# A change to a kernel

A Trainium2 kernel in raw Bass. Each change is traced through the code before it is run; then its result is given, and at the end why.

## The inputs

From the reference program:

~~~python
D_MODEL = 1024
BATCH = 1
SEQ = 512
DEPTH = 1
GRID_W = 64
CTX_LEN = 256
EPS = 1e-6
NA_HEADS = 8
HEAD_DIM = 64
NA_WIDTH = NA_HEADS * HEAD_DIM
NA_ROWS = 8
NA_COLS = 16
ROPE_THETA = 10000.0
SSD_HEADS = 8
SSD_HEAD_DIM = 64
SSD_WIDTH = SSD_HEADS * SSD_HEAD_DIM
SSD_GROUPS = 2
SSD_STATE = 128
SSD_CONV = 3
SSD_CHUNK = 128
GN = SSD_GROUPS * SSD_STATE
XBC_WIDTH = SSD_WIDTH + 2 * GN
MIX_WIDTH = NA_WIDTH + SSD_WIDTH
IN_WIDTH = 3 * NA_WIDTH + SSD_WIDTH + XBC_WIDTH + 2 * SSD_HEADS
D_FF = 2816
FFN_CONV = 3
N_MIXERS = 2
ATT_Q_HEADS = 16
ATT_KV_HEADS = 4
ATT_GROUP = ATT_Q_HEADS // ATT_KV_HEADS
ATT_HEAD_DIM = 64
WINDOW = 128
ATT_BLOCK = 128
REL_BUCKETS = 32
REL_MAX_DIST = 128
RET_HEADS = 4
RET_QK_DIM = D_MODEL // RET_HEADS
RET_V_DIM = 2 * RET_QK_DIM
RET_CHUNK = 128
ROPE_BASE = 10000.0
FFN_HIDDEN = -(-8 * D_MODEL // (3 * 256)) * 256
_drawn_inputs = setup_inputs
def setup_inputs(seed=0):
    out = dict(first_inputs(seed))
    for name, value in second_inputs(seed + 1).items():
        if name != "x":
            out[name + "_2"] = value
    return out
def setup_inputs(seed=0):
    import zlib
    import numpy as np
    out = dict(_drawn_inputs(seed))
    spreads = {}
    factors = {'ctx': 17.372,
     'rpb': 7.085,
     'ssd_conv_b': 8.0,
     'ssd_d': 8.0,
     'ffn_conv_b': 8.0,
     'att_sink_2': 8.0,
     'mix_norm_pre_2': 4.493,
     'mix_norm_post_2': 3.291,
     'ffn_norm_pre_2': 3.019,
     'ffn_norm_post_2': 4.415,
     'c_ctx': 5.075}
    for name, (base, spread) in spreads.items():
        noise = np.random.default_rng([zlib.crc32(name.encode()), seed]).standard_normal(out[name].shape)
        drawn = base * np.exp(spread * noise) if base else spread * noise
        out[name] = __import__('jax').numpy.asarray(drawn.astype(out[name].dtype))
    for name, factor in factors.items():
        out[name] = (out[name] * factor).astype(out[name].dtype)
    return out
~~~

## The kernel

This version passes the check below. Parts that the changes do not touch are left out, as marked.

~~~python
from contextlib import ExitStack
import concourse.bass as bass
import numpy as np
from concourse import mybir
ALU = mybir.AluOpType
ACT = mybir.ActivationFunctionType
F32 = mybir.dt.float32
F32R = mybir.dt.float32r
AX_X = mybir.AxisListType.X
P = 128
D = 1024
DC = D // P
S = 512
CTX = 256
ROWS = 8
EPS = 1e-6
NA_HEADS = 8
# ... lines 18 to 20 left out
FC = FF // P
QH = 16
BUCKETS, MAX_DIST, WINDOW = 32, 128, 128
NEG = -1e30
# ... lines 25 to 31 stand in the diff
def used_after(b):
    return 2 * (b + 1) + 5 * sevens_before(b + 1)
# ... lines 34 to 45 left out
WT = 48
# ... lines 47 to 61 left out
A_KT, A_KCT, A_X, A_XST, A_BT, A_CT, A_COS, A_SIN, A_TMP = 10752, 12800, 13824, 17920, 19968, 20992, 22016, 22528, 23040
# ... lines 63 to 65 left out
A_HIN, A_XW, A_STATE, A_XDT, A_CS, A_CB, A_ROWS, A_ROWSEL = 2048, [23040, 24576], 1024, 0, 10240, 14336, 15360, 17408
A_XR, A_HID, A_ROW2, A_T, A_SQ = 0, 4096, 15360, 21504, 23552
# ... lines 68 to 74 stand in the diff
    def __call__(self, ins):
        self.n += 1
        ins.then_inc(self.sem, 1)
        self.eng.wait_ge(self.sem, self.n + self.turn)
    def loop(self, i, per):
        self.turn, self.per, self.at = i * per, per, self.n
    def end(self, turns):
        assert self.n - self.at == self.per, (self.n - self.at, self.per)
        self.n, self.turn = self.at + self.per * turns, 0
def build(nc, T):
    es = ExitStack()
    with es:
        def sb(name, shape, dt=F32):
            return es.enter_context(nc.sbuf_tensor(name, shape, dt))
        def sem(name):
            return es.enter_context(nc.semaphore(name))
        ps = [es.enter_context(nc.psum_tensor(f"bank{i}", [P, 512], F32)) for i in range(8)]
# ... lines 92 to 94 left out
        h_hi = sb("h_hi", [P, DC, S], F32R)
        h_lo = sb("h_lo", [P, DC, S], F32R)
        ada = sb("ada_ring", [P, 2 * BLK])
# ... lines 98 to 118 left out
        def A(at, *dims):
            return view(arena, at, *dims)
        def par_(name, rows=P):
            return par[0:rows, PCOL[name][0]:PCOL[name][0] + PCOL[name][1]]
# ... lines 123 to 126 left out
        fconv = par_("fconv").rearrange("p (t n) -> p t n", t=4)
        wdt_parts = view(wdt_hl, 0, DC, 32)
        silu_c, mod1, gain1 = view(small, 0, DC, 2), view(small, 16, 16, 2), view(small, 48, DC, 2)
        modb = view(small, 64, 32)
        gain2 = view(small, 96, DC)
        mod2 = view(small, 104, 48)
        silu_c2, gain3, gain4 = view(small, 152, DC), view(small, 160, DC), view(small, 168, DC)
# ... lines 134 to 144 left out
        ada_in = [sem(f"ada_in{s}") for s in range(2)]
        row_in = [sem(f"row_in{s}") for s in range(4)]
        hi_done, lo_done = sem("hi_done"), sem("lo_done")
        half_used = sem("half_used")
        tile_free = sem("tile_free")
        rot_done = sem("rot_done")
        ctx_done, ctx_free = sem("ctx_done"), sem("ctx_free")
        silu_done, ada_used = sem("silu_done"), sem("ada_used")
# ... lines 153 to 155 left out
        xn_done, aff_done, h_low = sem("xn_done"), sem("aff_done"), sem("h_low")
        hctx_high, hctx_low = sem("hctx_high"), sem("hctx_low")
        tap_done, tap_silu = sem("tap_done"), sem("tap_silu")
        dt_done, dt_act, dt_dve = sem("dt_done"), sem("dt_act"), sem("dt_dve")
        tr_done, tr_out = sem("tr_done"), sem("tr_out")
        row1_done, row1_out, modb_ready = sem("row1_done"), sem("row1_out"), sem("modb_ready")
        brow_done, brow_sb, brow_out, copies_out = sem("brow_done"), sem("brow_sb"), sem("brow_out"), sem("copies_out")
# ... lines 163 to 169 stand in the diff
        o_done, o_sq, o_bias, o_root, o_inv, o_scaled = map(sem, ("o_done", "o_sq", "o_bias", "o_root", "o_inv", "o_scaled"))
        add_left, add_right, x_left, x_right, x_bias, x_root, x_inv, xn_left, xn_right = map(sem, (
# ... lines 172 to 178 left out
        brow_dram = nc.dram_tensor("bias_rows", (16, 512), F32, kind="Internal").ap()
        copies_dram = nc.dram_tensor("bias_copies", (16, P, 512), F32, kind="Internal").ap()
        block = es.enter_context(nc.Block())
        row_slot = [ada[:, 0:BLK], ada[:, BLK:], A(A_ACC1, BLK), A(A_ACC1 + BLK, BLK)]
        X, XR, HC = A(A_X, DC, S), A(A_XR, DC, S), A(A_HCTX, DC, CTX)
        row1, row2 = A(A_ROW1, 1024), A(A_ROW2, 1024)
        HID = A(A_HID, FC, S)
# ... lines 186 to 207 left out
        def load_ada(eng, src, c, off=0):
            eng.wait_ge(ada_used, c - 1 + off)
            s = c % 2
            eng.dma_start(ada[:, s * BLK:(s + 1) * BLK], src).then_inc(ada_in[s], 16)
        def load_block(sp, b, off=0, rate=None):
            if b >= 2 or not isinstance(off, int):
                sp.wait_ge(lo_done, low_after(b - 2) + (off if rate is None else rate))
            src = T["w"][bass.ds(b + off, 1)].rearrange("a p n -> p (a n)")
            sp.dma_start(w_raw[b % 2][:], src).then_inc(raw_in[b % 2], 16)
        def high(act, b, off=0, used=None):
            act.wait_ge(raw_in[b % 2], 16 * (b // 2 + 1) + off * 8)
            if b >= 2:
                act.wait_ge(half_used, used_after(b - 2 if used is None else used - 1) + 2 * off)
            nc.scalar.activation(w_hi[b % 2][:], w_raw[b % 2][:], ACT.Copy).then_inc(hi_done, 1)
        def low(pool, b, off=0, used=None):
# ... lines 223 to 229 left out
        def chunk_products(b, ft, bank, k, first=0, final=DC - 1):
            hi, lo = (w.rearrange("p (f k n) -> p f k n", f=2, k=DC) for w in (aside[b] if b in aside else (w_hi[b % 2][:, :], w_lo[b % 2][:, :])))
            for m, (w, x) in enumerate(((hi, h_hi), (hi, h_lo), (lo, h_hi))):
                last = nc.tensor.matmul(bank[:, :], w[:, ft, k, :], x[:, k, :], start=k == first and m == 0, stop=k == final and m == 2)
            return last
        def products(pe, b, ft, bank, off=0):
            if ft == 0:
                pe.wait_ge(lo_done, low_after(b) + off)
            for k in range(DC):
                last = chunk_products(b, ft, bank, k)
            last.then_inc(half_used, 1)
        def lead(pe, b, h_from, between=None):
# ... lines 242 to 250 left out
            pe.wait_ge(lo_done, low_after(b + 1))
# ... lines 252 to 255 left out
        def down_products(pe, b, off, gslot, bank_free=None):
            pe.wait_ge(lo_done, low_after(b) + off)
            hi, lo = (w[b % 2][:, :].rearrange("p (k f n) -> p k f n", k=2, f=DC) for w in (w_hi, w_lo))
            def product(k, f):
                for m, (w, x) in enumerate(((hi, h_hi), (hi, h_lo), (lo, h_hi))):
# ... lines 261 to 263 left out
            if bank_free is None:
                for k in range(2):
                    for f in range(DC):
                        last = product(k, f)
# ... lines 268 to 278 stand in the diff
            part, cols = slice(t * P, t * P + P), slice(512 * h, 512 * h + 512)
            for m, (x, n) in enumerate(((h_hi, 0), (h_lo, 0), (h_hi, 1))):
# ... lines 281 to 284 left out
        def last_rows(pe, blocks, slots):
# ... lines 286 to 294 left out
        root_done, sink_ready, scale_done, scale_out, sqf_done, sqf_used, res_mean, res_root, res_scale = map(sem, (
            "root_done", "sink_ready", "scale_done", "scale_out", "sqf_done", "sqf_used", "res_mean", "res_root", "res_scale"))
        row2_done, row2_out, root_final, mod2_part = map(sem, ("row2_done", "row2_out", "root_final", "mod2_part"))
        final_eps, warm, dots = small[:, 320:328], small[:, 328:329], small[:, 332:336]
        rcol = {r: small[:, 1000:1004] for r in range(7)}
        rcol[1], res_col = small[:, 1016:1018], small[:, 1012:1016]
        def squares(act, r, c, src, buf, n=S, scale=1.0):
# ... lines 302 to 305 left out
        def add_squares(dve, r, c, buf, n=S):
# ... lines 307 to 317 left out
        def mean(pe, r, buf, bank, n=S):
# ... lines 319 to 336 left out
        def root(act, r, bank, n=S, eps="eps"):
# ... lines 338 to 342 left out
        def spread(pe, r, bank, n=S, of=None):
# ... lines 344 to 349 left out
        def affine(act, m, gain, shift, xn, hb, aside=None, turned=None, slots=2):
            for c in range(DC):
                k = 8 * m + c
                act.wait_ge(xn_done, k + 1)
                src = turned(c) if turned else xn[:, c % 2, :] if m else X[:, c, :]
                if c == 0 and m in (1, 2):
                    nc.scalar.activation(h_hi[:, c, :], src, ACT.Identity, bias=shift(c), scale=gain(c)).then_inc(aff_done, 1)
                    continue
                nc.scalar.activation(h_hi[:, c, :], src, ACT.Identity, bias=shift(c), scale=gain(c))
                if k >= 2 and slots == 2:
                    act.wait_ge(h_low, k - 1)
                nc.scalar.activation(hb[:, c % slots, :], src, ACT.Identity, bias=shift(c),
                                     scale=gain(c)).then_inc(aff_done, 1)
                if c == 2 and aside:
                    aside()
        def normalise(dve, link, m, src, xn, hb, bank, gain, shift, aside=None, slots=2):
            for c in range(DC + 1):
                if c < DC:
                    k = 8 * m + c
                    if k >= 2:
                        dve.wait_ge(aff_done, k - 1)
                    nc.vector.tensor_tensor(xn[:, c % 2, :], src[:, c, :], ps[bank][:, :], ALU.mult).then_inc(xn_done, 1)
                if c == 0:
                    dve.wait_ge(xn_done, 8 * m + 1)
                    link(nc.vector.tensor_scalar(hb[:, 0, :], xn[:, 0, :], gain, shift, ALU.mult, ALU.add))
                if c >= 1:
                    dve.wait_ge(aff_done, 8 * m + c)
                    nc.vector.tensor_tensor(h_lo[:, c - 1, :], hb[:, (c - 1) % slots, :], h_hi[:, c - 1, :],
# ... lines 378 to 385 stand in the diff
        XRT, XN, turn_sum = A(A_XRT, 4, D), A(A_XN, 4, D), A(A_TURN, 2, D)
        junk, junk_end = A(A_JUNK, 2, 512), A(A_HID, 2, 512)
        prow = [A(A_PROW, D), A(A_PROW + D, D)]
        y_part, y_inverse, y_mean = small[:, 336:344], small[:, 344:348], small[:, 348:352]
        x_part, x_inverse, x_mean = small[:, 352:360], small[:, 360:364], small[:, 364:368]
        wdt_ready, hctx_scaled, xr_done, v2_done, v2_free, mod2_ready, wdt_h = map(sem, (
            "wdt_ready", "hctx_scaled", "xr_done", "v2_done", "v2_free", "mod2_ready", "wdt_h"))
        F_OUT, F_UP, F_QKV, F_UP2 = 24, 32, 76, 88
# ... lines 394 to 400 left out
        class Stage:
            def __init__(self, first, f, order, conv, full, sums, buffers):
                self.first, self.f, self.order, self.conv = first, f, order, conv
                self.used, self.high, self.low = used_after(first - 1), high_after(first - 1), low_after(first - 1)
                self.dve = order * (1 + 3 * SEVENS)
                self.h_full, self.h_sums = A(full, DC, S), A(sums, 4, 4, 256)
                self.h_quarter = {(k, n): self.h_full[:, 4 * k:4 * k + 4, 256 * n:256 * n + 256] for k in range(2) for n in range(2)}
                self.part = [[w[(first + p // 4) % 2][:, p % 4 * 512:p % 4 * 512 + 512] for p in range(7)] for w in (w_hi, w_lo)]
                self.p1_copy, self.p5_copy, self.u3, self.u4 = ([buffers[:, 2048 * u + 256 * k:2048 * u + 256 * k + 256] for u in range(2)] for k in range(4))
                self.conv_out, self.gate, self.value = ([buffers[:, 2048 * u + 512 * k:2048 * u + 512 * k + 512] for u in range(2)] for k in (0, 2, 3))
            def raw(self, n, q):
                return w_raw[(self.first + n) % 2][:, 512 * q:512 * q + 512]
            def source(self, n, p):
# ... lines 414 to 420 stand in the diff
        v_win = [A(at, 4, 256) for at in (A_VT, A_VT + 1024, A_ZT, A_ZT + 1024)]
        for t in range(4):
# ... lines 423 to 430 left out
        for c in range(0, 6, 2):
            src = [(bT, k * 128) if k < 4 else (bcT, (k - 4) * 128) for k in (c, c + 1)]
# ... lines 433 to 440 left out
        def attention1_pe(pe, turns):
            s = at1
            def scores(G):
# ... lines 444 to 448 left out
                for part in range(2):
                    for odd in range(2):
                        rows, bank = slice(64 * odd, 64 * odd + 64), ps[SCORE1[(2 * G + odd) % 4]]
# ... lines 452 to 456 left out
            def turn(G, odd):
# ... lines 458 to 493 left out
        def attention1_act(act, turns):
# ... lines 495 to 511 left out
            def out_high(G):
                act.wait_ge(s["pv"], G + 1)
                hi, lo, src = out1(G)
# ... lines 515 to 527 left out
        def attention1_dve(dve, turns):
# ... lines 529 to 539 left out
            def inverse(G):
                two = slice(2 * G % 16, 2 * G % 16 + 2)
                dve.wait_ge(s["probs"], 2 * G + 2)
                nc.vector.reciprocal(row_inv[:, two], row_sum[:, two]).then_inc(s["rinv"], 1)
            def out_low(G):
                dve.wait_ge(s["ohi"], G + 1)
                hi, lo, src = out1(G)
# ... lines 547 to 1047 left out
        def _(sp):
# ... lines 1049 to 1073 left out
            sp.wait_ge(ada_used, 24)
            def load_bias1(variant):
                for r in range(ROWS):
                    sp.dma_start(bias_tab[variant][16 * r:16 * r + 16, :],
                                 T["rpb"][variant][:, (7 - r) * NA_HEADS * 32:(15 - r) * NA_HEADS * 32]).then_inc(bias_in, 16)
# ... lines 1079 to 1082 left out
            for b in range(12, 16):
                load_block(sp, b)
            src = bass.AP(tensor=brow_dram.tensor, offset=0, ap=[[512, QH], [0, P], [1, 512]])
            sp.wait_ge(brow_out, 16)
# ... lines 1087 to 1105 stand in the diff
            load_block(sp, 50)
            sp.wait_ge(mod2_ready, 1)
            sp.wait_ge(g_split, 11)
            def load_bias2(g):
                src = bass.AP(tensor=copies_dram.tensor, offset=4 * g * 512 * P + P - 1, ap=[[511, P], [512 * P, 4], [1, 384]])
                sp.dma_start(b2[:, g % 2], src).then_inc(bias2_in[g % 2], 16)
# ... lines 1112 to 1120 stand in the diff
                load_bias2(g)
            load_block(sp, 58)
            def load_sevens(b):
                for k in range(4):
                    load_block(sp, b + k)
                with sp.Fori(0, 9) as i:
                    for u in range(2):
                        load_block(sp, b + 4 + u, 2 * i, rate=8 * i)
# ... lines 1129 to 1135 left out
            for t in range(4):
                sp.wait_ge(add_left, 4 + t + 1)
                sp.dma_start(T["out"][:, t, 0:512], XRT[:, t, 0:512]).then_inc(out_done, 16)
# ... lines 1139 to 1142 left out
        def _(pool):
# ... lines 1144 to 1169 left out
            def pool_sevens(st):
                low_slot(st, 0, 0)
                low_turned(st, 2)
                low_turned(st, 0)
                low_slot(st, 0, 2)
                low_turned(st, 3)
                low_slot(st, 0, 5)
                low_slot(st, 0, 6)
                pool_turn(st, 0, weigh=False)
                pool_turn(st, 1)
                with pool.Fori(0, 8) as i:
                    pool_turn(st, 2, i)
                    pool_turn(st, 3, i)
                pool_turn(st, 18)
                if st.conv:
                    weighed(st, 18)
                more_sums(st, 19)
                b = st.first + SEVENS + 1
                for q in range(4):
                    if q == 3 and st.conv:
                        weighed(st, 19)
                    pool.wait_ge(hi_done, high_after(b - 1) + q + 1)
                    if q == 3:
                        pool.wait_ge(lo_done, low_after(b - 1))
                    part = slice(512 * q, 512 * q + 512)
                    last = nc.gpsimd.tensor_tensor(w_lo[b % 2][:, part], w_raw[b % 2][:, part], w_hi[b % 2][:, part], ALU.subtract)
                last.then_inc(lo_done, 1)
            def lows(b0, blocks):
                with pool.Fori(0, blocks // 2) as i:
                    low(pool, b0, 2 * i)
                    low(pool, b0 + 1, 2 * i)
            low(pool, 0)
            low(pool, 1)
            lows(2, 2)
            lows(4, 6)
            lows(10, B_OUT - 10)
            attention1_pool(pool)
            ssd_pool()
            pool.wait_ge(lo_done, B_OUT + 3)
# ... lines 1209 to 1215 stand in the diff
                    nc.gpsimd.tensor_copy(SQF[:, 2, :], SQF[:, 0, :]).then_inc(sqf_used, 1)
                else:
                    pool.wait_ge(sqf_used, f)
                    nc.gpsimd.tensor_tensor(SQF[:, 2, :], SQF[:, 2, :], SQF[:, f % 2, :], ALU.add).then_inc(sqf_used, 1)
            low(pool, B_DOWN + 8)
            low(pool, B_DOWN + 9)
# ... lines 1222 to 1245 left out
        def _(pe):
# ... lines 1247 to 1259 left out
            rows = A(A_ACC1, 2048)
# ... lines 1261 to 1366 left out
            def tiles(b0, f0, turns):
                with pe.Fori(0, turns) as i:
# ... lines 1369 to 1388 stand in the diff
                        pe.wait_ge(lo_done, st.low + 4 * n + BY_POOL[p] + 8 * i)
                    else:
                        pe.wait_ge(seven_low, st.dve + 1 + 3 * n + BY_DVE[p] + 6 * i)
                    if n == 0 and p in (3, 4, 6):
                        pe.wait_ge(t_low, 3 * st.order + {3: 1, 4: 2, 6: 3}[p])
                    if n and p == 0:
                        pe.wait_ge(seven_snap, 40 * st.order + 2 * n + 4 * i)
                    if n and p == 1:
                        pe.wait_ge(seven_sum, 80 * st.order + 4 * n + 8 * i)
                    if p == 4:
                        pe.wait_ge(seven_snap, 40 * st.order + 2 * n + 1 + 4 * i)
                    if p in (5, 6):
                        pe.wait_ge(seven_sum, 80 * st.order + 4 * n + (2 if p == 5 else 1) + 8 * i)
# ... lines 1402 to 1407 left out
            def sevens(st):
                seven(st, 0)
                seven(st, 1)
                with pe.Fori(0, 9) as i:
                    seven(st, 2, i)
                    seven(st, 3, i)
# ... lines 1414 to 1453 left out
            for ft in (0, 1):
                for k in range(4, DC):
                    last = chunk_products(B_OUT + 1, ft, ps[2 + ft], k)
                last.then_inc(half_used, 1)
            rest(B_OUT, F_OUT, 2)
            mean_head(pe, 2, SQ2, 4)
            mean_last(pe, 2, SQ2, 4)
# ... lines 1461 to 1468 stand in the diff
            for t in range(4):
                last = nc.tensor.matmul(ps[4][:, 4 + t:5 + t], SQF[:, 2, t * P:(t + 1) * P], con_("mean")[:, 0:1], start=True, stop=True)
# ... lines 1471 to 1475 left out
            def one_tile(b0, f0, n):
                pe.wait_ge(tile_free, f0 + n - 3)
# ... lines 1478 to 1599 left out
        def _(act):
# ... lines 1601 to 1687 left out
            def act_sevens(st, plain):
                act.wait_ge(aff_done, 32 if not st.conv else 16)
                copy_a21(st, 0)
                high_slot(st, 0, 0)
                plain(0)
                turned_highs(st, range(4))
                for p in (1, 2, 3):
                    high_slot(st, 0, p)
                plain(1)
                for p in (4, 5, 6):
                    high_slot(st, 0, p)
                copy_a21(st, 1)
                act_turn(st, 0, silu=False)
                act_turn(st, 1)
                with act.Fori(0, 8) as i:
                    act_turn(st, 2, i)
                    act_turn(st, 3, i)
                act_turn(st, 18, copy=False)
                last_act_turn(st)
# ... lines 1707 to 1732 left out
            for c in range(DC):
                nc.scalar.activation(hc_hi[:, c, :], HC[:, c, :], ACT.Identity, bias=mod1[:, c, 1:2], scale=gain1[:, c, 1:2]).then_inc(hctx_high, 1)
                act.wait_ge(hctx_high, 2 * c + 1)
                nc.scalar.activation(HC[:, c, :], HC[:, c, :], ACT.Identity, bias=mod1[:, c, 1:2],
                                     scale=gain1[:, c, 1:2]).then_inc(hctx_high, 1)
            taps = 0
# ... lines 1739 to 1744 left out
            for n, (kind, j) in enumerate(KINDS):
# ... lines 1746 to 1754 left out
                if kind in ("xs", "b", "c"):
# ... lines 1756 to 1759 left out
                    for dst, src, buf, made, summed in todo:
# ... lines 1761 to 1764 left out
                        nc.scalar.activation(buf, src, ACT.Identity, bias=conv[:, 3, m:m + 1],
                                             scale=conv[:, 1, m:m + 1]).then_inc(tap_done, 1)
# ... lines 1767 to 1812 left out
                    attention1_act(act, range(1))
            attention1_act(act, range(2, 4))
# ... lines 1815 to 1847 stand in the diff
                act.wait_ge(tile_free, f_end)
                act.wait_ge(half_used, used_after(b0 - 1))
                hidden_high(slice(18, 20), 4)
                hidden_high(slice(20, 22), 6)
                high(act, b0 + 2)
                with act.Fori(0, 2) as i:
# ... lines 1854 to 1879 left out
            for k in range(2):
                act.wait_ge(row2_done, 1)
                nc.scalar.activation(row2[:, 512 * k:512 * k + 512], ps[5 + k][:, :], ACT.Copy).then_inc(row2_out, 1)
            for n in range(8):
                act.wait_ge(tile_free, F_OUT + n + 1)
                squares(act, 2, n, XR[:, n, :], SQ2)
                if n in (3, 5):
                    high(act, B_OUT + n // 2 + 2)
                if n == 6:
# ... lines 1889 to 1901 stand in the diff
            act.wait_ge(root_final, 2)
            down_act(B_DOWN, F_QKV, both_squares, True)
            root(act, 3, 4, eps="epseps")
            act.wait_ge(mod2_ready, 1)
            def residual_root():
                act.wait_ge(res_mean, 1)
                nc.scalar.activation(res_col, ps[4][:, 4:8], ACT.Sqrt, bias=con_("eps")).then_inc(res_root, 1)
# ... lines 1909 to 1959 left out
            def y_rooted(q, t):
                act.wait_ge(o_sq, 2 * q + 2)
                act.wait_ge(o_bias, q + 1)
                nc.scalar.activation(y_inverse[:, t:t + 1], y_part[:, 2 * t + 1:2 * t + 2], ACT.Sqrt, bias=y_mean[:, t:t + 1],
                                     scale=1.0 / D).then_inc(o_root, 1)
            def x_statistic(t):
# ... lines 1966 to 1969 left out
                nc.scalar.activation(x_inverse[:, t:t + 1], x_part[:, 2 * t:2 * t + 1], ACT.Sqrt, bias=x_mean[:, t:t + 1],
                                     scale=1.0 / D).then_inc(x_root, 1)
            def normal_right(t):
                act.wait_ge(x_inv, t + 1)
                nc.scalar.activation(XN[:, t, 512:D], XRT[:, t, 512:D], ACT.Copy, scale=x_inverse[:, t:t + 1]).then_inc(xn_right, 1)
            for t in range(4):
# ... lines 1976 to 1979 left out
                y_rooted(t, t)
                if t:
# ... lines 1982 to 1987 stand in the diff
                nc.scalar.activation(up2.gate[u], ps[2 * u][:, :], ACT.Silu).then_inc(tap_silu, 1)
            act_sevens(up2, plain_silu)
            act.wait_ge(tile_free, F_UP2 + 44)
            high(act, B_DOWN2 + 2)
            with act.Fori(0, 3) as i:
# ... lines 1993 to 2009 left out
        def _(dve):
            link = Chain(dve, dve_ch)
# ... lines 2012 to 2018 left out
            def last_sums(st, n, i=0):
# ... lines 2020 to 2022 left out
                nc.vector.tensor_tensor(sum4, st.raw(n, 1), sum2, ALU.subtract).then_inc(w_sum, 1)
                nc.vector.tensor_tensor(sum3, st.raw(n, 0), a21, ALU.subtract).then_inc(w_sum, 1)
            def low_slot(st, n, p, i=0):
                dve.wait_ge(hi_done, st.high + 7 * n + p + 1 + 14 * i)
                nc.vector.tensor_tensor(st.part[1][p], st.source(n, p), st.part[0][p], ALU.subtract).then_inc(seven_low, 1)
            def left_gate(st, n, i=0):
                dve.wait_ge(half_used, st.used + 7 * n + 3 + 14 * i)
                dve.wait_ge(seven_snap, 40 * st.order + 2 * n + 1 + 4 * i)
                nc.vector.tensor_tensor(st.gate[n % 2].rearrange("p (a b) -> p a b", a=2), ps[5][:, :].rearrange("p (a b) -> p a b", a=2),
                                        st.p1_copy[n % 2].unsqueeze(1).to_broadcast([P, 2, 256]), ALU.add).then_inc(seven_sum, 1)
            def third_sum(st, n, i=0):
                dve.wait_ge(half_used, st.used + 7 * n + 4 + 14 * i)
                dve.wait_ge(seven_sum, 80 * st.order + 4 * n + 1 + 8 * i)
                nc.vector.tensor_tensor(st.u3[n % 2], product_at[3], st.gate[n % 2][:, 256:512], ALU.add).then_inc(seven_sum, 1)
            def right_gate(st, n, i=0):
                dve.wait_ge(half_used, st.used + 7 * n + 6 + 14 * i)
                dve.wait_ge(seven_more, 40 * st.order + 2 * n + 1 + 4 * i)
                nc.vector.tensor_tensor(st.gate[n % 2][:, 256:512], product_at[5], st.u4[n % 2], ALU.add).then_inc(seven_sum, 1)
# ... lines 2041 to 2047 stand in the diff
                dve.wait_ge(tap_silu, 17 + 22 + n + 2 * i)
                dve.wait_ge(seven_more, 40 * st.order + 2 * n + 2 + 4 * i)
                dve.wait_ge(seven_sum, 80 * st.order + 4 * n + 4 + 8 * i)
                nc.vector.tensor_tensor(HID[:, bass.ds(n + 2 + 2 * i, 1), :].rearrange("p a n -> p (a n)"), st.gate[n % 2], st.value[n % 2],
# ... lines 2052 to 2058 stand in the diff
                if n:
                    left_value(st, n - 1, i)
                first_sums(st, n + 1, i)
                last_sums(st, n + 1, i)
                if n:
                    finish(st, n - 1, i)
                left_gate(st, n, i)
                low_slot(st, n + 1, 1, i)
                third_sum(st, n, i)
                low_slot(st, n + 1, 3, i)
                low_slot(st, n + 1, 4, i)
                right_gate(st, n, i)
            def turned_sums(st):
                sums, quarter = st.h_sums, st.h_quarter
                nc.vector.tensor_tensor(sums[:, 0], quarter[0, 1], quarter[0, 0], ALU.subtract).then_inc(t_sum, 1)
                dve.wait_ge(t_sum, 4 * st.order + 1)
                nc.vector.tensor_tensor(sums[:, 1], quarter[1, 1], sums[:, 0], ALU.subtract).then_inc(t_sum, 1)
# ... lines 2076 to 2078 left out
            def dve_sevens(st, plain, split, turns):
# ... lines 2080 to 2104 left out
                dve.wait_ge(lo_done, low_after(b - 1))
                quarter_low(3).then_inc(lo_done, 1)
# ... lines 2107 to 2109 left out
            def add_ada1(c):
                s = c % 2
                dve.wait_ge(ada_in[s], 16 * (c // 2 - 3))
                for f in range(2):
                    at, src = 2 * (c - 8) + f, ada[:, s * BLK + f * D:s * BLK + (f + 1) * D]
# ... lines 2115 to 2131 stand in the diff
                nc.vector.scalar_tensor_tensor(out=buf[:, 0:n - 1], in0=src[:, 1:n], scalar=w[:, 2, m], in1=buf[:, 0:n - 1],
                                               op0=ALU.mult, op1=ALU.add).then_inc(done, 1)
# ... lines 2134 to 2165 left out
            def rope(src, dst, scale, turned=None, windows=False):
# ... lines 2167 to 2181 left out
                one, two = (tmp[:, k, :].rearrange("p (r t c) -> p r t c", r=ROWS, t=4) for k in range(2))
# ... lines 2183 to 2218 left out
            taps = 0
            for n, (kind, j) in enumerate(KINDS):
# ... lines 2221 to 2223 left out
                bank, cbank = ps[n % 4], ps[4 + n % 2][:, 0:CTX]
# ... lines 2225 to 2281 left out
            nc.vector.tensor_tensor(w_lo[0][:], w_raw[0][:], w_hi[0][:], ALU.subtract).then_inc(lo_done, 1)
            for n in range(8):
                if n >= 2:
# ... lines 2285 to 2333 stand in the diff
                hidden_low(g0 + 10, slice(16, 18), 2)
                hidden_low(g0 + 11, slice(14, 16), 0)
            down_dve(0, True)
            for f in range(DC):
                dve.wait_ge(half_used, used_after(B_DOWN + 6) + f + 1)
                nc.vector.scalar_tensor_tensor(out=XR[:, f, :], in0=ps[f][:, :], scalar=modb[:, 24 + f:25 + f], in1=XR[:, f, :],
# ... lines 2340 to 2352 left out
            for n in range(12):
# ... lines 2354 to 2356 left out
                bank = ps[n % 4]
                if n < 2:
                    dve.wait_ge(qk_high, n + 1)
                    for k in range(4):
                        to, of = slice(64 * (k % 2), 64 * (k % 2) + 64), slice(64 * (k // 2), 64 * (k // 2) + 64)
                        last = nc.vector.tensor_tensor(k2[to, 2 * n + k // 2, 1, :], bank[of, :], k2[to, 2 * n + k // 2, 0, :], ALU.subtract)
                elif n < 4:
                    last = nc.vector.tensor_copy(vt2[:, n - 2, :], bank[:, :])
                else:
                    dve.wait_ge(qk_high, n - 1)
                    for k in range(2):
# ... lines 2368 to 2373 stand in the diff
                        nc.vector.tensor_copy(vtok2[:, t].rearrange("p g n -> p (g n)"),
                                              ps[4 + t // 2][:, 256 * (t % 2):256 * (t % 2) + 256]).then_inc(v2_free, 1)
            attention2_dve(dve, link, 0)
            def row_mean(q, t):
                dve.wait_ge(o_sq, 2 * q + 1)
                nc.vector.tensor_scalar(y_mean[:, t:t + 1], y_part[:, 2 * t:2 * t + 1], 1.0 / D, EPS, ALU.mult, ALU.add).then_inc(o_bias, 1)
# ... lines 2380 to 2383 left out
            def add_row(q, t):
                dve.wait_ge(o_root, q + 1)
                nc.vector.reciprocal(y_inverse[:, t:t + 1], y_inverse[:, t:t + 1]).then_inc(o_inv, 1)
                dve.wait_ge(o_inv, q + 1)
                dve.wait_ge(o_scaled, 2 * q + 2)
                for h, added in enumerate((add_left, add_right)):
                    half = slice(512 * h, 512 * h + 512)
                    nc.vector.scalar_tensor_tensor(out=XRT[:, t, half], in0=turn_sum[:, t % 2, half], scalar=y_inverse[:, t:t + 1],
                                                   in1=XRT[:, t, half], op0=ALU.mult, op1=ALU.add).then_inc(added, 1)
# ... lines 2393 to 2476 left out
def kernel(**inputs):
# ... lines 2478 to 2482 left out
    def tiles(w, order=None):
        t = w.reshape(DC, P, -1, P)
        if order is not None:
            t = t[:, :, order]
        n = t.shape[2]
        return t.reshape(DC, P, n // 2, 2, P).transpose(2, 1, 3, 0, 4).reshape(n // 2, P, BLK)
    def down(w):
        return np.concatenate([rows(w[:14 * P]), tiles(w[14 * P:])])
    def rows(w):
# ... lines 2492 to 2502 left out
    ada2 = a["ada_w_2"][0].reshape(D, 24, 2, P).transpose(1, 3, 2, 0).reshape(24, P, BLK)
    f32 = np.float32
    conv = np.concatenate([a["ssd_conv_w"][0], a["ssd_conv_b"]])
    fconv = np.concatenate([a["ffn_conv_w"][0], a["ffn_conv_b"]])
# ... lines 2507 to 2524 left out
    rows = np.zeros((16, 15, NA_HEADS, WT), f32)
# ... lines 2526 to 2537 left out
    T = {k[:-5]: nc.dram_tensor(k, v.shape, mybir.dt.from_np(v.dtype), kind="ExternalInput").ap() for k, v in arrays.items()}
# ... lines 2539 to 2543 left out
~~~

## The check

Each version is built for the chip and then run in the instruction-level simulator with its race detector on. The run must end, and the outputs must be finite and agree with the reference within bounds. A version can fail by a data race, a semaphore race, a deadlock, NaN or inf, wrong values, a read of memory that it has not written, or a refusal by the build. The simulator fills memory that was never written with NaN and refuses most reads of bytes that still belong to an earlier tile. The race detector takes semaphore waits and drains, with what follows from them, as order. Queue order serves between TensorE's matmuls and transposes, except in the row-tile case below; on another engine it does not order a compute instruction's write after an earlier compute instruction's read, whatever the distance. It also counts as data races, when nothing orders them, two engines on one PSUM bank and 32-partition quadrant, reads included; two matmuls from different row tiles of one tiling mode into one bank and quadrant; and two Pool instructions in which different Q7 cores both read or both write the same 16 partitions, the cores being counted from each operand's start partition. A wait on an engine's compute instruction covers its earlier compute instructions. Most reads of SBUF or PSUM bytes last written under another tensor's name are refused, padding included.

## Change 1, to the kernel above

~~~diff
--- before.py
+++ after.py
@@ -25,7 +25,7 @@
 BLK = 2048
 B_IN, B_OUT, B_UP, B_DOWN = 0, 12, 16, 38
 B_QKV, B_O, B_UP2, B_DOWN2, B_END = 49, 55, 59, 81, 92
-SEVENS, FIRSTS = 20, (B_UP2 + 2,)
+SEVENS, FIRSTS = 20, (B_UP + 2, B_UP2 + 2)
 QUARTERED = tuple(b + SEVENS + k for b in FIRSTS for k in range(2))
 def sevens_before(b):
     return sum(min(max(b - first, 0), SEVENS) for first in FIRSTS)
@@ -68,7 +68,7 @@
 A2_PT, A2_BIAS, A2_Q, A2_K, A2_PROB = 2048, 5120, 8192, 16384, 20480
 A_PROW, A_TURN, A_XN, A_JUNK, A_XRT = 0, 2048, 16384, 20480, 24576
 A_OVER = 8192
-A_ASIDE = {17: 0, 50: 0, 57: 0, 58: 4096, 90: 8192, 91: 12288}
+A_ASIDE = {17: 2048, 50: 0, 57: 0, 58: 4096, 90: 8192, 91: 12288}
 class Chain:
     def __init__(self, eng, sem):
         self.eng, self.sem, self.n, self.turn = eng, sem, 0, 0
@@ -163,7 +163,6 @@
         bias_in, bias2_in = sem("bias_in"), [sem(f"bias2_in{s}") for s in range(2)]
         qk_high = sem("qk_high")
         down_free = sem("down_free")
-        low_chunks_read = sem("low_chunks_read")
         g_hi, g_split = sem("g_hi"), sem("g_split")
         out_done = sem("out_done")
         xrt_ps, xrt_out, prow_ps, prow_out = sem("xrt_ps"), sem("xrt_out"), sem("prow_ps"), sem("prow_out")
@@ -268,11 +267,11 @@
                     last.then_inc(half_used, 1)
                 return
             for k in range(2):
-                for f in range(4, DC):
+                for f in range(4):
                     product(k, f)
             pe.wait_ge(tile_free, bank_free)
             for k in range(2):
-                for f in range(4):
+                for f in range(4, DC):
                     last = product(k, f)
                 last.then_inc(half_used, 1)
         def row_product(w, slot, k, t, h, start, stop):
@@ -378,8 +377,8 @@
                                             ALU.subtract).then_inc(h_low, 1)
                 if c == 4 and aside:
                     aside()
-        t_sum, t_high, t_low, w_sum, seven_low, seven_snap, seven_sum, seven_more, a21_copied = map(sem, (
-            "t_sum", "t_high", "t_low", "w_sum", "seven_low", "seven_snap", "seven_sum", "seven_more", "a21_copied"))
+        t_sum, t_high, t_low, w_sum, seven_low, seven_snap, seven_sum, seven_more, a21_copied, seven_taps = map(sem, (
+            "t_sum", "t_high", "t_low", "w_sum", "seven_low", "seven_snap", "seven_sum", "seven_more", "a21_copied", "seven_taps"))
         SQ1, SQ2, SQF = A(A_TMP, 3, 512), A(A_SQ, 3, 512), view(ada, 0, 3, 512)
         HB1 = A(A_BT, 2, 512)
         XN2, HB2 = A(A_T, 2, 512), A(A_T + 1024, 2, 512)
@@ -414,7 +413,12 @@
                 return (self.raw(n, 0), sum2, self.raw(n, 1), sum3, sum1, sum4, self.raw(n, 3))[p]
             def raw_loaded(self, n):
                 return raw_in[(self.first + n) % 2], 16 * ((self.first + n) // 2 + 1)
-        up2 = Stage(B_UP2 + 2, 88, 0, False, 11264, 7168, ada[:, :])
+        up1 = Stage(B_UP + 2, 32, 0, True, 6144, 24576, A(24576, 4096))
+        up2 = Stage(B_UP2 + 2, 88, 1, False, 11264, 7168, ada[:, :])
+        ROW_AT = (*range(12), *range(20, 24), *range(12, 20))
+        ROW_TURN = {q: 2 + 3 * (q - 6) for q in range(6, 12)}
+        def ada2_slot(q):
+            return ada[:, q % 2 * BLK:q % 2 * BLK + BLK] if q < 16 or q % 2 else A(A_T, BLK)
         def tokens(v, c0, w):
             return v.rearrange("p (r c) -> p r c", r=ROWS)[:, :, c0:c0 + w]
         TR = []
@@ -1087,19 +1091,31 @@
             sp.dma_start(copies_dram, src).then_inc(copies_out, 16)
             sp.wait_ge(sd["y"], 4)
             sp.dma_start(XR, T["x"].rearrange("p (c n) -> p c n", c=DC)).then_inc(x_again, 16)
-            for u in range(2):
-                load_block(sp, B_UP + u)
-                load_ada(sp, T["ada2"][u], 24 + u)
+            def load_row(q):
+                sp.wait_ge(ada_used, 24 + q - 1)
+                sp.dma_start(ada2_slot(q), T["ada2"][ROW_AT[q]]).then_inc(ada_in[q % 2], 16)
+            load_block(sp, B_UP)
+            for q in range(4):
+                load_row(q)
+            load_block(sp, B_UP + 1)
+            load_row(4)
+            load_row(5)
             load_block(sp, B_UP + 2)
-            with sp.Fori(1, 11) as i:
-                for u in range(2):
-                    load_block(sp, B_UP + 1 + u, 2 * i)
-                    load_ada(sp, T["ada2"][bass.ds(u + 2 * i, 1)].rearrange("a p n -> p (a n)"), 24 + u, 2 * i)
-            load_block(sp, B_DOWN + 1)
-            for u in range(2):
-                load_block(sp, B_DOWN + 2 + u)
-            for u in range(2):
-                load_ada(sp, T["ada2"][22 + u], 46 + u)
+            load_block(sp, B_UP + 3)
+            load_row(6)
+            load_row(7)
+            for n in range(2, SEVENS):
+                load_block(sp, B_UP + 2 + n)
+                for q in range(8, 12):
+                    if n == ROW_TURN[q - 2] + 3:
+                        load_row(q)
+            load_block(sp, B_DOWN)
+            load_row(12)
+            load_row(13)
+            for b in range(B_DOWN + 1, B_DOWN + 4):
+                load_block(sp, b)
+            load_row(14)
+            load_row(15)
             with sp.Fori(0, 4) as i:
                 for u in range(2):
                     load_block(sp, B_DOWN + 4 + u, 2 * i)
@@ -1112,9 +1128,11 @@
             sp.wait_ge(copies_out, 16)
             load_bias2(0)
             load_bias2(1)
-            with sp.Fori(0, 3) as i:
-                for u in range(2):
-                    load_block(sp, 51 + u, 2 * i)
+            sp.wait_ge(h_low, 24)
+            for k in range(8):
+                if k < 6:
+                    load_block(sp, 51 + k)
+                load_row(16 + k)
             load_block(sp, 57)
             for g in (2, 3):
                 sp.wait_ge(at2["nmax"], of1["nmax"] + 16 * (g - 1))
@@ -1209,7 +1227,8 @@
             low(pool, B_OUT + 3)
             low(pool, B_UP)
             low_aside(pool, B_UP + 1)
-            lows(B_UP + 2, 28)
+            pool_sevens(up1)
+            lows(B_DOWN + 2, 6)
             def plain_sum(f):
                 pool.wait_ge(sqf_done, f + 1)
                 if f == 0:
@@ -1369,20 +1388,6 @@
                     for n in range(4):
                         pe.wait_ge(tile_free, f0 + n - 3 + 4 * i)
                         products(pe, b0 + n // 2, n % 2, ps[n], 2 * i)
-            def last_turn(b, f):
-                for n in (0, 1):
-                    pe.wait_ge(tile_free, f + n - 3)
-                    products(pe, b, n, ps[n])
-                pe.wait_ge(tile_free, f)
-                pe.wait_ge(lo_done, b + 2)
-                for k in range(4):
-                    for ft in (0, 1):
-                        last = chunk_products(b + 1, ft, ps[2 + ft], k)
-                last.then_inc(low_chunks_read, 1)
-                for ft in (0, 1):
-                    for k in range(4, DC):
-                        last = chunk_products(b + 1, ft, ps[2 + ft], k)
-                    last.then_inc(half_used, 1)
             def seven(st, n, i=0):
                 for p in range(7):
                     if p in BY_POOL:
@@ -1461,8 +1466,7 @@
             spread(pe, 2, 4).then_inc(scale_out, 1)
             pe.wait_ge(tile_free, F_UP)
             lead(pe, B_UP, 8)
-            tiles(B_UP + 2, F_UP + 4, 9)
-            last_turn(B_UP + 20, F_UP + 40)
+            sevens(up1)
             down(B_DOWN, 0, 3, F_QKV)
             spread(pe, 3, 5).then_inc(scale_out, 1)
             pe.wait_ge(sqf_used, 8)
@@ -1815,33 +1819,6 @@
             high(act, B_OUT + 1)
             attention1_act(act, range(4, NG + 2))
             ssd_act(act)
-            def gate(b0, f0, conv_taps, u, i=0, split=True):
-                act.wait_ge(tile_free, f0 + 2 * u - 2 + 4 * i)
-                act.wait_ge(half_used, 2 * b0 + 2 * u + 1 + 4 * i)
-                buf, bank = HB2[:, u % 2, :], ps[2 * (u % 2)]
-                if conv_taps:
-                    j = 2 * i + u
-                    nc.scalar.activation(buf, bank[:, :], ACT.Identity, bias=fconv[:, 3, bass.ds(j, 1)],
-                                         scale=fconv[:, 1, bass.ds(j, 1)]).then_inc(tap_done, 1)
-                    act.wait_ge(tile_free, f0 + 2 * u + 1 + 4 * i)
-                    nc.scalar.activation(buf, buf, ACT.Silu).then_inc(tap_silu, 1)
-                else:
-                    nc.scalar.activation(buf, bank[:, :], ACT.Silu).then_inc(tap_silu, 1)
-                if split:
-                    high(act, b0 + u + 2, 2 * i)
-            def glu(b0, f0, conv_taps, n):
-                if conv_taps:
-                    high(act, b0 + 2)
-                    gate(b0, f0, conv_taps, 0, split=False)
-                    gate(b0, f0, conv_taps, 1)
-                with act.Fori(1 if conv_taps else 0, 10) as i:
-                    gate(b0, f0, conv_taps, 0, i)
-                    gate(b0, f0, conv_taps, 1, i)
-                gate(b0, f0, conv_taps, 20)
-                for t in range(2):
-                    act.wait_ge(low_chunks_read, n)
-                    nc.scalar.activation(h_hi[:, 2 * t:2 * t + 2, :], HID[:, 2 * t:2 * t + 2, :], ACT.Copy).then_inc(g_hi, 1)
-                gate(b0, f0, conv_taps, 21)
             def hidden_high(chunk, slot):
                 nc.scalar.activation(h_hi[:, slot:slot + 2, :], HID[:, chunk, :], ACT.Copy).then_inc(g_hi, 1)
             def down_act(b0, f_end, squares_of, blocks_after):
@@ -1889,13 +1866,19 @@
                     high_aside(act, B_UP + 1)
             root(act, 2, 4)
             act.wait_ge(modb_ready, 1)
-            affine(act, 1, lambda c: gain2[:, c:c + 1], lambda c: modb[:, 8 + c:9 + c], XN2, HB2)
-            glu(B_UP, F_UP, True, 1)
+            affine(act, 1, lambda c: gain2[:, c:c + 1], lambda c: modb[:, 8 + c:9 + c], XN2, up1.h_full, slots=DC)
+            def plain_gate(u):
+                buf = HID[:, 2 + u, :]
+                act.wait_ge(half_used, 2 * B_UP + 2 * u + 1)
+                nc.scalar.activation(buf, ps[2 * u][:, :], ACT.Identity, bias=fconv[:, 3, u:u + 1], scale=fconv[:, 1, u:u + 1]).then_inc(tap_done, 1)
+                act.wait_ge(tile_free, F_UP + 2 * u + 1)
+                nc.scalar.activation(buf, buf, ACT.Silu).then_inc(tap_silu, 1)
+            act_sevens(up1, plain_gate)
             def both_squares(f):
                 act.wait_ge(down_free, f + 1)
                 squares(act, 3, f, XR[:, f, :], SQ2, scale=final_eps[:, f:f + 1])
                 if f == 0:
-                    act.wait_ge(ada_used, 48)
+                    act.wait_ge(ada_used, 40)
                 if f >= 2:
                     act.wait_ge(sqf_used, f - 1)
                 nc.scalar.activation(SQF[:, f % 2, :], XR[:, f, :], ACT.Square).then_inc(sqf_done, 1)
@@ -1982,6 +1965,7 @@
                     normal_right(t - 1)
             x_statistic(3)
             normal_right(3)
+            act.wait_ge(mod2_ready, 2)
             affine(act, 3, lambda c: gain4[:, c:c + 1], lambda c: mod2[:, 24 + c:25 + c], None, up2.h_full, turned=lambda c: ps[4 + c % 4][:, :], slots=DC)
             def plain_silu(u):
                 act.wait_ge(half_used, used_after(B_UP2 - 1) + 2 * u + 1)
@@ -2041,7 +2025,7 @@
             def left_value(st, n, i=0):
                 dve.wait_ge(half_used, st.used + 7 * n + 7 + 14 * i)
                 nc.vector.tensor_tensor(st.value[n % 2][:, 0:256], product_at[6], st.u3[n % 2], ALU.add).then_inc(seven_sum, 1)
-            def taps(st, n):
+            def outer(st, n):
                 dve.wait_ge(tap_done, 16 + 22 * st.order + n + 1)
                 outer_taps(st.conv_out[n % 2], st.gate[n % 2], fconv, slice(n + 2, n + 3), S, seven_taps)
             def gated_sums(st, n, i=0):
@@ -2052,7 +2036,7 @@
                                         ALU.mult).then_inc(tile_free, 2)
             def finish(st, n, i=0):
                 if st.conv:
-                    taps(st, n)
+                    outer(st, n)
                 else:
                     gated_sums(st, n, i)
             def dve_turn(st, n, i=0):
@@ -2115,17 +2099,16 @@
                     last = nc.vector.tensor_tensor_reduce(out=src, in0=src, in1=row1, scale=1.0, scalar=par_("adab")[:, 16 + at:17 + at],
                                                           op0=ALU.mult, op1=ALU.add, accum_out=modb[:, at:at + 1])
                 last.then_inc(ada_used, 1)
-            def add_ada2(j, off=0):
-                s = j % 2
-                dve.wait_ge(ada_in[s], 16 * ((24 + j) // 2 - 3) + 8 * off)
+            def add_row(q):
+                s, j, rows = q % 2, ROW_AT[q], ada2_slot(q)
+                dve.wait_ge(ada_in[s], 16 * ((24 + q) // 2 - 3))
                 for f in range(2):
-                    src = ada[:, s * BLK + f * D:s * BLK + (f + 1) * D]
+                    src = rows[:, f * D:(f + 1) * D]
                     last = nc.vector.tensor_tensor_reduce(out=src, in0=src, in1=row2, scale=1.0, scalar=0.0, op0=ALU.mult,
                                                           op1=ALU.add, accum_out=dots[:, 2 * s + f:2 * s + f + 1])
                 last.then_inc(ada_used, 1)
-                dve.wait_ge(ada_used, 24 + j + 1 + off)
-                two = bass.ds(2 * j + 2 * off, 2)
-                nc.vector.tensor_tensor(mod2[:, two], dots[:, 2 * s:2 * s + 2], par_("adab2")[:, two], ALU.add).then_inc(mod2_part, 1)
+                dve.wait_ge(ada_used, 24 + q + 1)
+                nc.vector.tensor_tensor(mod2[:, 2 * j:2 * j + 2], dots[:, 2 * s:2 * s + 2], par_("adab2")[:, 2 * j:2 * j + 2], ALU.add).then_inc(mod2_part, 1)
             def outer_taps(buf, src, w, m, n, done):
                 link(nc.vector.scalar_tensor_tensor(out=buf[:, 1:n], in0=src[:, 0:n - 1], scalar=w[:, 0, m], in1=buf[:, 1:n],
                                                     op0=ALU.mult, op1=ALU.add))
@@ -2285,49 +2268,46 @@
                     add_output(n)
                 if n < DC - 1:
                     add_squares(dve, 2, n, SQ2)
+                if n == 0:
+                    dve.wait_ge(row2_out, 2)
+                if n < 6:
+                    add_row(n)
             scale_of(dve, 2)
             dve.wait_ge(scale_out, 3)
-            normalise(dve, link, 1, XR, XN2, HB2, 4, gain2[:, 0:1], modb[:, 8:9])
+            normalise(dve, link, 1, XR, XN2, up1.h_full, 4, gain2[:, 0:1], modb[:, 8:9], slots=DC)
             def hidden_low(n, chunk, slot):
                 dve.wait_ge(g_hi, n)
                 nc.vector.tensor_tensor(h_lo[:, slot:slot + 2, :], HID[:, chunk, :], h_hi[:, slot:slot + 2, :], ALU.subtract)\
                     .then_inc(g_split, 1)
-            def gated(u, i=0):
-                j, buf, bank = 2 * i + u, HB2[:, u % 2, :], 2 * (u % 2)
-                dve.wait_ge(tap_done, 14 + u + 1 + 2 * i)
-                outer_taps(buf, ps[bank], fconv, bass.ds(j, 1), S, tile_free)
-                if u < 2:
-                    add_ada2(u, 2 * i)
-                dve.wait_ge(tap_silu, 14 + u + 1 + 2 * i)
-                dve.wait_ge(half_used, 2 * B_UP + 2 * u + 2 + 4 * i)
-                nc.vector.tensor_tensor(HID[:, bass.ds(j, 1), :].rearrange("p a n -> p (a n)"), buf, ps[bank + 1][:, :],
-                                        ALU.mult).then_inc(tile_free, 1)
-            dve.wait_ge(row2_out, 2)
-            with dve.Fori(0, 10) as i:
-                link.loop(i, 2)
-                gated(0, i)
-                gated(1, i)
-                link.end(10)
-            gated(20)
-            hidden_low(1, slice(0, 2), 0)
-            hidden_low(2, slice(2, 4), 2)
-            gated(21)
+            def plain_conv(u):
+                buf = HID[:, 2 + u, :]
+                dve.wait_ge(tap_done, 14 + u + 1)
+                outer_taps(buf, ps[2 * u], fconv, slice(u, u + 1), S, tile_free)
+                dve.wait_ge(tap_silu, 14 + u + 1)
+                dve.wait_ge(half_used, 2 * B_UP + 2 * u + 2)
+                nc.vector.tensor_tensor(HID[:, u, :], buf, ps[2 * u + 1][:, :], ALU.mult).then_inc(tile_free, 1)
+            def turns1():
+                row_of = {turn: q for q, turn in ROW_TURN.items()}
+                for n in range(SEVENS - 1):
+                    dve_turn(up1, n)
+                    if n in row_of:
+                        add_row(row_of[n])
+            dve_sevens(up1, plain_conv, lambda t: hidden_low(1 + t, slice(2 * t, 2 * t + 2), 2 * t), turns1)
             def down_dve(g0, with_ada):
                 hidden_low(g0 + 3, slice(18, 20), 4)
                 hidden_low(g0 + 4, slice(20, 22), 6)
                 if with_ada:
-                    add_ada2(20)
-                    add_ada2(21)
+                    add_row(12)
+                    add_row(13)
                 with dve.Fori(0, 2) as i:
                     for t in (2, 3):
                         hidden_low(g0 + t + 3 + 2 * i, bass.ds(2 * t + 4 * i, 2), 2 * (t % 2))
                 if with_ada:
-                    add_ada2(22)
-                    add_ada2(23)
-                    dve.wait_ge(mod2_part, 24)
+                    add_row(14)
+                    add_row(15)
+                    dve.wait_ge(mod2_part, 16)
                     link(nc.vector.scalar_tensor_tensor(out=gain3, in0=mod2[:, 8:16], scalar=1.0, in1=par_("mixpre"), op0=ALU.add, op1=ALU.mult))
                     nc.vector.tensor_tensor(gain3, gain3, par_("final"), ALU.mult)
-                    nc.vector.scalar_tensor_tensor(out=gain4, in0=mod2[:, 32:40], scalar=1.0, in1=par_("ffnpre"), op0=ALU.add, op1=ALU.mult)
                     nc.vector.tensor_tensor(post1, mod2[:, 16:24], par_("mixpost"), ALU.mult)
                     nc.vector.tensor_tensor(post2, mod2[:, 40:48], par_("ffnpost"), ALU.mult).then_inc(mod2_ready, 1)
                 hidden_low(g0 + 9, slice(12, 14), 0)
@@ -2368,6 +2348,12 @@
                         last = nc.vector.scalar_tensor_tensor(out=q2[64:128, 2 * (n - 4) + k, :], in0=bank[64 * k:64 * k + 64, :], scalar=0.125,
                                                               in1=q2[0:64, 2 * (n - 4) + k, :], op0=ALU.mult, op1=ALU.subtract)
                 last.then_inc(tile_free, 1)
+                if 1 <= n <= 8:
+                    add_row(15 + n)
+                if n == 8:
+                    dve.wait_ge(mod2_part, 24)
+                    nc.vector.scalar_tensor_tensor(out=gain4, in0=mod2[:, 32:40], scalar=1.0, in1=par_("ffnpre"), op0=ALU.add,
+                                                   op1=ALU.mult).then_inc(mod2_ready, 1)
                 if n == 8:
                     dve.wait_ge(v2_done, 1)
                     for t in range(4):
~~~

### Trace

1. Hunks in order.
- `FIRSTS` gains `B_UP + 2` = 18: `used_after`, `sevens_before` and `QUARTERED` shift.
- `A_ASIDE[17]` moves 0 -> 2048. `low_chunks_read` goes and `seven_taps` is added.
- `down_products` swaps its f halves.
- `up1` is added: `h_full` at arena 6144, `h_sums` and buffers both at 24576. `ROW_AT`, `ROW_TURN` and `ada2_slot` are added.
- SP: rows load by `load_row`. Rows 16..23 now load among blocks 51..56, even ones into `A(A_T, BLK)`.
- Pool, PE, ACT and DVE replace the up loop by `sevens(up1)` and its partners.
- `both_squares` waits `ada_used` 40. ACT waits `mod2_ready` 2.
- DVE: `add_row` runs in the residual loop, in `turns1`, in `down_dve`, and in the QKV loop for `1 <= n <= 8`. `gain4` moves to n = 8.

2. Row order. `ROW_AT` maps q 0..11 to j 0..11, q 12..15 to j 20..23, and q 16..23 to j 12..19. After 16 rows, `mod2` columns 0..23 and 40..47 are made. `gain3` needs 8:16, `post1` 16:24 and `post2` 40:48, all behind `mod2_part` 16. `gain4` needs 32:40 (j 16..19) and the shift needs 24:32 (j 12..15), behind `mod2_part` 24 and `mod2_ready` 2. Every column has a writer before its reader.

3. Row slots. `load_row(q)` waits `ada_used >= 24 + q - 1`, so rows 0..q-2 are consumed. For q = 2 that is 25, row 0 done. For q = 16 it is 39, rows 0..14 done. For q = 18 it is 41, row 16 done, and row 18 reuses `A_T`. `add_row(0)` waits `ada_in[0] >= 16*(12-3)` = 144, the old value for j = 0; `add_row(23)` waits 16*20 = 320. One load per slot is outstanding, so the counts are exact.

4. Could SP deadlock on rows 2 and 3, queued before block `B_UP + 1`? They need `add_row(0)` and `add_row(1)`, which stand after n = 0 and 1 of the residual loop. ACT first meets `high_aside(act, B_UP + 1)` at n = 6. DVE has passed n = 1 with only blocks up to `B_UP`, so no cycle shows there. Rows 6 and 7 follow blocks 18 and 19; rows 4 and 5 are consumed at n = 4 and 5. `ROW_TURN` gives rows 6..11 turns 2, 5, 8, 11, 14, 17. Row 8 is loaded at SP's n = 5, after row 6's turn 2, and used at turn 8. That order closes.

5. SQF shares `ada` columns 0..1535 with row slot 0. `both_squares` waits `ada_used` 40, meaning rows 0..15 are consumed. Later even rows go to `A_T` and odd rows to columns 2048 upward, so SQF is clear of them. `load_row(16)` stands behind `sp.wait_ge(h_low, 24)`, so the third normalisation has finished its HB2 reads, and its XN2 reads precede those on ACT and feed them.

6. Up stage memory. HID is 4096 to 15360 (22 * 512). `up1.h_full` is 6144 to 10240, chunks 4..11. `plain_gate` writes chunks 2 and 3 and `plain_conv` chunks 0 to 3: disjoint from `up1.h_full`. `h_sums` and the buffers coincide at 24576..28672. Can ACT's first `p1_copy` (sum 0's bytes) overtake Pool's `low_turned(st, 0)`? The bodies of `act_turn` and `low_turned` are left out, so this stays open. The base of `A_ASIDE` is left out too.

7. Down stage. `h_hi` and `h_lo` slots 4..7 are filled by `hidden_high(slice(18, 20), 4)` and its partner. For the first down block, `product(k, f)` with f 0..3 now precedes the `tile_free` wait and f 4..7 follows it. HID chunks 0..3 are split first, into slots 0..3, by `hidden_low(1 + t, ...)` in `dve_sevens`, which agrees with the swap. The lines left out of `dve_sevens` and `last_act_turn` hold the rest.

8. The moved reads of `row2`. `row2 = A(A_ROW2, 1024)` is arena 15360..16384. `add_row` reads it as `in1=row2`. Formerly its last reads were in `down_dve`. Now rows 16..23 read it during QKV, the last at n = 8. Who writes those bytes then? `A2_Q` is 8192. The DVE line writes `q2[64:128, 2 * (n - 4) + k, :]` with `bank[64 * k:64 * k + 64, :]`, 512 wide, n = 4..11, k = 0, 1. Indices 0..15 give 16 * 512 = 8192 words, 8192 to 16384, exactly up to `A2_K`. At n = 11 the indices are 14 and 15: 8192 + 14*512 = 15360 to 16384. That is `row2`, all of it. At n = 10 the write is 14336..15360, clear of it.

9. Is the n = 11 write behind the last `row2` read? For DVE's own write, yes: `add_row(23)` waits `ada_used` 48 on its own reads before going on. The other half, `q2[0:64, 14:16]`, is the high part. DVE reads it as `in1=q2[0:64, ...]` after `dve.wait_ge(qk_high, n - 1)`, so another engine writes it and raises `qk_high`, evidently ACT, reading the bank. Its body is left out.

10. What that write can depend on. PE's tile 11 waits `tile_free >= f0 + n - 3` = `F_QKV + 8`, met when DVE has finished n = 0..7. That increment, `last.then_inc(tile_free, 1)`, precedes `add_row(22)` in the n = 7 trip, and `add_row(23)` comes after n = 8's increment. So tile 11 may be multiplied, and its high part written, while DVE is still reading `row2` for rows 22 and 23. It is a likely timing too: row 23's load waits `ada_used` 46 (row 21, in trip n = 6), and the Trainium skill's DMA page puts about 2 microseconds of fixed cost on each transfer, during which DVE sits at `add_row(23)`.

11. Could weights close it? Tile 11 uses block 54. SP issues block 54 at k = 3, behind `load_row(18)`, which needs only row 16. Rows 22 and 23 come after it. Could `mod2_ready` 2 close it? The printed ACT wait stands before the later `affine(act, 3, ...)`, long after QKV. Could `v2_free` close it? It follows `add_row(23)`, but no printed wait before tile 11 uses it, and `v2` serves tokens in banks 4 and 5. Nothing visible orders the `row2` reads before the high write. The Trainium skill's overview says engines are unsynchronised except through semaphores.

12. Remaining places. The `A_T` rows end at n = 7 (row 22), before DVE's tile 11 release. `up2` buffers in `ada` come after `mod2_ready` 2. `up2` gets order 1, and `17 + 22 + n` on `tap_silu` agrees with 16 + 22 gates and no seven-turn offset lost.

13. Weighing. The `row2` overlap with `q2[14:16]` is set by printed addresses, and the printed waits leave DVE's reads and the high write unordered on every schedule, unless an unseen ACT wait covers it. The `h_sums` question is weaker. A data race on arena 15360..16384 during QKV is the forecast; the damage to `mod2` rows would come after the detector's report.

Verdict before the run: it fails with a data race (chance of passing: 21 in 100).

### Result

The version passed the check. It also gave the right result on a Trainium2 chip.

## Why change 1 passed

A near version deadlocked:

~~~text
DeadlockException: Deadlock detected!
simulate(): machine quiescent with 11 timeline(s) still parked — deadlock:
  Core 0: PL waits for ACT, ACT waits for PL.
  The program has branches, so an instruction said to be still to come may never run.
  Core 0: PL is stuck at I-587 (EventSemaphore, just before kernel.py:227): hi_done (Sem116) is 15 and must be >= 16. ACT I-7242 (Activation, kernel.py:220) would add 1, but comes 5 instructions after I-7235, where ACT is stuck; 126 more instructions would add to it.
[cut]
~~~

From that version to this one:

~~~diff
--- before.py
+++ after.py
@@ -1096,11 +1096,10 @@
                 sp.dma_start(ada2_slot(q), T["ada2"][ROW_AT[q]]).then_inc(ada_in[q % 2], 16)
             load_block(sp, B_UP)
-            load_row(0)
+            for q in range(4):
+                load_row(q)
             load_block(sp, B_UP + 1)
-            for q in (1, 2, 3):
-                load_row(q)
-            load_block(sp, B_UP + 2)
             load_row(4)
             load_row(5)
+            load_block(sp, B_UP + 2)
             load_block(sp, B_UP + 3)
             load_row(6)
~~~

The easiest place to break is the order on SP's queue, because that queue carries both weight blocks and rows, as before, and `add_row(n)` now stands in DVE's residual loop, ahead of highs that those blocks wait for. `load_block` holds SP at `sp.wait_ge(lo_done, low_after(b - 2)...)`, so block `B_UP + 1` (17) waits for the low part of block 15. Pool makes that after ACT's `high(act, B_OUT + n // 2 + 2)` at n = 3, which stands behind `act.wait_ge(tile_free, F_OUT + n + 1)`. DVE feeds that count, and its trips contain `add_row(n)`.

The near version queued row 1 behind block 17. DVE would then stop in `add_row(1)`, ACT would not reach the n = 3 high, and Pool could not make low 15. The message agrees: `hi_done` is 15 and must be 16, and ACT stands five instructions before the activation that would add 1. DVE's and SP's stops are not in the part of the message shown, so those two links are likely.

Here `for q in range(4)` puts rows 0 to 3 ahead of block 17, so n = 0 to 3 can run. Rows 4 and 5 come ahead of block 18, which needs low 16, hence the high at n = 5. The near version had that second cycle too (not run). The rule comes from the code: a queue stops at its first unmet wait.

The trace in hindsight. Steps 10 and 13 failed; steps 8, 9 and 11 read the printed lines rightly. The overlap of `row2` with the last `q2` slices is arithmetically right, but the writer of the high half was only called "evidently ACT", and its waits are left out. Step 13 turned "unless an unseen ACT wait covers it" into the forecast. The run reported no race; which line orders the pair is not printed. The sound conclusion was an open question.

Step 4 asked the right question but passed over its decisive line. It says "ACT first meets `high_aside(act, B_UP + 1)` at n = 6", although `if n in (3, 5):` puts the highs of blocks 15 and 16 earlier. It never asked what block 17 waits for. `load_block`, `low(pool, B_OUT + 3)` and that `if` show why rows 0 to 2 must precede block 17, and rows 3 and 4 block 18: in each trip `add_output(n)` comes before `add_row(n)`, so rows 3 and 5 stand earlier than these lines require. Step 7 misread the swap in `down_products`: `f` is the output tile, accumulated in bank `ps[f]` (DVE later reads `in0=ps[f][:, :]`), and not a slot of `h_hi`, so the swap concerns which banks are free before the `tile_free` wait and not the order in which HID chunks are split. Step 6's open overlap of `h_sums` and the buffers also gave no report in the passing run.

To carry over. When loads for a second consumer are threaded into a queue that already waits on slot reuse, follow each wait back through every engine to see whether it needs a load queued behind it. An address overlap whose ordering lines are left out is an open question, and not a found race.
